# A change to a kernel

A Trainium2 kernel in raw Bass. Each change is traced through the code before it is run; then its result is given, and at the end why.

## The inputs

From the reference program:

~~~python
D_MODEL = 1024
BATCH = 1
SEQ = 256
DEPTH = 2
HEAD_DIM = 64
ROPE_THETA = 10000.0
NORM_EPS = 1e-6
Q_BLOCK = 128
D_FF = 2816
A_HEADS = 4
IDX_HEADS = 4
IDX_DIM = 64
DSA_TOPK_MAX = 256
B_HEADS = 4
MOBA_BLOCK = 256
MOBA_TOPK = 3
C_HEADS = 8
C_GROUPS = 2
C_REP = C_HEADS // C_GROUPS
CMP_BLOCK = 32
CMP_STRIDE = 16
CMP_HIDDEN = 128
SLC_BLOCK = 64
SLC_TOPN = 16
WINDOW = 512
FORCE_SCORE = 1e30
N_BRANCH = 3
A_WIDTH = A_HEADS * HEAD_DIM
B_WIDTH = B_HEADS * HEAD_DIM
C_WIDTH = C_HEADS * HEAD_DIM
IN_SIZES = (A_WIDTH, 2 * HEAD_DIM, IDX_HEADS * IDX_DIM, IDX_DIM, IDX_HEADS, 3 * B_WIDTH, C_WIDTH, 6 * C_GROUPS * HEAD_DIM, 3 * C_HEADS, N_BRANCH * D_MODEL)
IN_COLS = sum(IN_SIZES)
kernel_name = 'hybrid_dsa_moba_nsa_macaron'
_drawn_inputs = setup_inputs
def setup_inputs(seed: int = 0) -> dict:
    key = jax.random.key(seed)
    k = jax.random.split(key, 22)
    L, D = DEPTH, D_MODEL
    def nrm(kk, shape, fan_in):
        return jax.random.normal(kk, shape, jnp.float32) * (fan_in ** -0.5)
    def gain(kk, shape):
        return 1.0 + 0.05 * jax.random.normal(kk, shape, jnp.float32)
    cmp_in = CMP_BLOCK * HEAD_DIM
    return {
        'x': jax.random.normal(k[0], (BATCH, SEQ, D), jnp.float32),
        'ffn1_norm': gain(k[1], (L, D)),
        'ffn1_w_gate': nrm(k[2], (L, D, D_FF), D),
        'ffn1_w_up': nrm(k[3], (L, D, D_FF), D),
        'ffn1_w_down': nrm(k[4], (L, D_FF, D), D_FF),
        'mix_norm': gain(k[5], (L, D)),
        'w_in': nrm(k[6], (L, D, IN_COLS), D),
        'cmp_pos_k': 0.1 * jax.random.normal(k[7], (L, CMP_BLOCK, HEAD_DIM), jnp.float32),
        'cmp_w1_k': nrm(k[8], (L, cmp_in, CMP_HIDDEN), cmp_in),
        'cmp_w2_k': nrm(k[9], (L, CMP_HIDDEN, HEAD_DIM), CMP_HIDDEN),
        'cmp_pos_v': 0.1 * jax.random.normal(k[10], (L, CMP_BLOCK, HEAD_DIM), jnp.float32),
        'cmp_w1_v': nrm(k[11], (L, cmp_in, CMP_HIDDEN), cmp_in),
        'cmp_w2_v': nrm(k[12], (L, CMP_HIDDEN, HEAD_DIM), CMP_HIDDEN),
        'w_branch_a': nrm(k[13], (L, A_WIDTH, D), A_WIDTH),
        'w_branch_b': nrm(k[14], (L, B_WIDTH, D), B_WIDTH),
        'w_branch_c': nrm(k[15], (L, C_WIDTH, D), C_WIDTH),
        'w_out': nrm(k[16], (L, D, D), D),
        'ffn2_norm': gain(k[17], (L, D)),
        'ffn2_w_gate': nrm(k[18], (L, D, D_FF), D),
        'ffn2_w_up': nrm(k[19], (L, D, D_FF), D),
        'ffn2_w_down': nrm(k[20], (L, D_FF, D), D_FF),
        'final_norm': gain(k[21], (D,)),
    }
def setup_inputs(seed=0):
    import zlib
    import numpy as np
    out = dict(_drawn_inputs(seed))
    spreads = {}
    factors = {'cmp_pos_k': 8.0}
    for name, (base, spread) in spreads.items():
        noise = np.random.default_rng([zlib.crc32(name.encode()), seed]).standard_normal(out[name].shape)
        drawn = base * np.exp(spread * noise) if base else spread * noise
        out[name] = jnp.asarray(drawn.astype(out[name].dtype))
    for name, factor in factors.items():
        out[name] = (out[name] * factor).astype(out[name].dtype)
    return out
~~~

## The kernel

This version passes the check below. Parts that the changes do not touch are left out, as marked.

~~~python
from contextlib import ExitStack
import numpy as np
import concourse.bass as bass
from concourse import mybir
F32 = mybir.dt.float32
F32R = mybir.dt.float32r
BF16 = mybir.dt.bfloat16
ALU = mybir.AluOpType
ACT = mybir.ActivationFunctionType
AX_X = mybir.AxisListType.X
ds = bass.ds
P = 128
SEQ, D, DFF, DEPTH = 256, 1024, 2816, 2
NT = SEQ // P
KD = D // P
HD = 64
# ... lines 17 to 30 left out
SLAB = 2048
FSTEP = 256
NSTEP = DFF // FSTEP
FFN_SLABS = 3 * NSTEP
MIX_SLABS = 33
LAYER_SLABS = 2 * FFN_SLABS + MIX_SLABS
# ... lines 37 to 40 left out
NQB, NKB, NRB = 10, 8, 16
# ... lines 42 to 54 left out
SCORE_ORDER = [(1, 0), (0, 1), (3, 0), (2, 1), (1, 1), (0, 0), (3, 1), (2, 0)]
PAIRS = ["I", "C", "B", "S0", "W0", "S1", "W1", "A"]
ENDS = ["B", "W0", "W1", "A"]
SLOTS = [0, 1, 2, 3, 4, 5, 6, None, 7, None]
def pair_at(e):
    return SLOTS[e] if 0 <= e < len(SLOTS) else None
FIRST = [(0, 0, 1), (0, 1, 1), (0, 2, 1), (0, 3, 1), (1, 0, 1), (1, 1, 1), (1, 2, 2), (2, 0, 2), (2, 2, 2)]
PIECE = {p[:2]: n for n, p in enumerate([p for p in FIRST if p[1] + p[2] < 4])}
LAST_PIECE = {p[0]: p[1] for p in FIRST}
HEAD_COLS = {0: (0, 1), 2: (2, 3), 4: (4, 5), 5: (6, 7)}
X_PARTS = ((0, 256), (256, 256), (512, 512))
LAST_ORDER = [0, 2, 1, 3]
V_STEPS = 246
SETUP_WARM, SETUP_G = 1, 19
def build(nc, x_in, ffn1_w_gate, ffn1_w_up, ffn1_w_down, w_in, cmp_w1_k, cmp_w2_k, cmp_w1_v, cmp_w2_v,
          w_branch_a, w_branch_b, w_branch_c, w_out, ffn2_w_gate, ffn2_w_up, ffn2_w_down, final_norm,
          rows_dram, cos_t, sin_t, out):
    ctx = ExitStack()
    with ctx:
        def sb(name, shape, dt=F32):
            return ctx.enter_context(nc.sbuf_tensor(name, shape, dt))
        def sem(name):
            return ctx.enter_context(nc.semaphore(name))
        raw = sb("raw", [P, 3, SLAB])
        whi = sb("whi", [P, 3, SLAB], F32R)
        wlo = sb("wlo", [P, 3, SLAB], F32R)
        x = sb("x", [P, NT, D])
        ht_hi = sb("ht_hi", [P, KD, SEQ], F32R)
        ht_lo = sb("ht_lo", [P, KD, SEQ], F32R)
        at_hi = sb("at_hi", [P, 2, SEQ], F32R)
        at_lo = sb("at_lo", [P, 2, SEQ], F32R)
# ... lines 86 to 91 stand in the diff
        gate = gr[:, :].rearrange("p (t b c) -> p t b c", t=NT, b=3)
        rs = gr[:, 0:NT * NRB * P].rearrange("p (t b c) -> p t b c", t=NT, b=NRB)
        cmpm = gr[:, NT * NRB * P:NT * NRB * P + 1024].rearrange("p (v j c) -> p v j c", v=2, j=16)
        q_t = sb("q_t", [P, NQB, SEQ])
        k_t = sb("k_t", [P, NKB, SEQ])
        prob_all = sb("prob", [P, 2 * 1536])
        prob = prob_all[:, :].rearrange("p (b c) -> p b c", b=2)
        p_t = sb("p_t", [P, 3, 512])
        hid_rows = p_t[:, 2, 0:P]
        w1_k = sb("w1_k", [P, 1024])
        w1 = [[v.rearrange("p (j c) -> p j c", j=8) for v in halves] for halves in
              ((w1_k[:, :], gr[:, 512:1536]),
               (prob_all[:, 1024:2048], p_t[:, 0:2, :].rearrange("p f c -> p (f c)")))]
        pc_t = w1_k[:, 0:SEQ]
        sc_t = w1_k[:, SEQ:2 * SEQ]
        qn_t = prob[:, 1, 512:1536].rearrange("p (b c) -> p b c", b=4)
        bt_hi = sb("bt_hi", [P, 2, SEQ], F32R)
        bt_lo = sb("bt_lo", [P, 2, SEQ], F32R)
        cos_s = sb("cos_s", [P, NT, HD])
        sin_s = sb("sin_s", [P, NT, HD])
        rtmp = prob[:, 0, 0:NT * 8 * HD].rearrange("p (t h c) -> p t h c", t=NT, h=8)
        xg = gr[:, D:3 * D].rearrange("p (m c) -> p m c", m=4)
        last_ms = sb("last_ms", [P, 2 * NT])
        warm = sb("warm", [P, 1])
        ident = sb("ident", [P, P])
        ident_b = sb("ident_b", [P, P], BF16)
        fold = sb("fold", [P, 64])
        cmask = sb("cmask", [P, NT, SEQ])
        kmask_b = sb("kmask_b", [P, NT, CPAD], BF16)
        valid = sb("valid", [P, NT])
        hsel = sb("hsel", [P, 8])
# ... lines 123 to 144 left out
        v_blk = scr[:, 512:1024].rearrange("p (h c) -> p h c", h=8)
        ps = ctx.enter_context(nc.psum_tensor("ps", [P, 8, 512], F32))
        def gain(l, n, k):
            c = (n % 3 * DEPTH + l + n // 3) * KD + k
            return cols[:, c:c + 1]
        def pos_c(l, v):
            c = 3 * DEPTH * KD + (v * DEPTH + l) * 16
# ... lines 152 to 154 left out
        def w2v(l):
            return w2_all[:, l, 2, :]
        raw_in = [sem(f"raw_in{n}") for n in range(3)]
        hi_done = sem("hi_done")
        lo_done = sem("lo_done")
        slab_used = sem("slab_used")
        waited = sem("waited")
        x_in_sb = [sem(f"x_in{n}") for n in range(3)]
        ones_in = sem("ones_in")
        first_in = [sem(f"first_in{n}") for n in range(len(FIRST) - 3)]
        first_hi = sem("first_hi")
        head_ps = sem("head_ps")
        head_hi = sem("head_hi")
        first_lo = sem("first_lo")
        warmed = sem("warmed")
        rows_in = sem("rows_in")
        tables_in = sem("tables_in")
        setup_pe = sem("setup_pe")
        setup_v = sem("setup_v")
        setup_g = sem("setup_g")
        setup_w = sem("setup_w")
        w1_in = [sem(f"w1_in{v}") for v in range(2)]
        compressed_ps = sem("compressed_ps")
        x_new = sem("x_new")
        xt_ps = sem("xt_ps")
        hth = sem("hth")
        htl = sem("htl")
        ssq_done = sem("ssq_done")
        rstd_ready = sem("rstd_ready")
        sub_out = sem("sub_out")
# ... lines 185 to 190 stand in the diff
        fill_ps = sem("fill_ps")
        fill_a = sem("fill_a")
        v_step = sem("v_step")
        cg_done = sem("cg_done")
        cmp_ps = sem("cmp_ps")
        gelu_t = sem("gelu_t")
        gate_t = sem("gate_t")
        gate_ready = sem("gate_ready")
        sc_ps = sem("sc_ps")
        cscores_ps = sem("cscores_ps")
        cscores_out = sem("cscores_out")
        exp_done = sem("exp_done")
        exp_half = sem("exp_half")
        odd_done = sem("odd_done")
        pt_ps = sem("pt_ps")
        pt_a = sem("pt_a")
        o_ps = sem("o_ps")
        heads_hi = sem("heads_hi")
        ot_ps = sem("ot_ps")
        ot_h = sem("ot_h")
        y_ps = sem("y_ps")
        out_done = sem("out_done")
        last_msq = sem("last_msq")
        last_rstd = sem("last_rstd")
        xg_done = sem("xg_done")
        scaled_out = [sem(f"scaled_out{m}") for m in range(4)]
        at_step = {}
        def ends(l, f):
            return l == DEPTH - 1 and f == 1
        def first_bank(f):
# ... lines 221 to 227 left out
        def of(s):
            return s if isinstance(s, tuple) else (0, s)
# ... lines 230 to 234 left out
        def wait_used(eng, l, s):
            i, c = of(s)
            eng.wait_ge(slab_used, l * LAYER_SLABS + i * 3 + (c + 1 + 3))
# ... lines 238 to 250 left out
            if t == 0:
                return ps[:, 4, :].rearrange("p (j e c) -> p j e c", j=2, e=2)
            return ps[:, 2:4, :].rearrange("p e (j c) -> p j e c", j=2)
        def score_head(t, h):
            return score_views(t)[:, h // 2, h % 2, :]
        def prob_view(b, t):
            a, w = (0, P) if t == 0 else (512, SEQ)
            return prob[:, b, a:a + 4 * w].rearrange("p (h c) -> p h c", h=4)
        def heads_of(pair):
            if pair == "A":
                return QBLK["A"], KBLK["A"], 0, lambda h: A_V, A_Q
            if pair == "I":
                return QBLK["I"], KBLK["I"], 0, None, None
            if pair == "B":
                return QBLK["B"], KBLK["B"], 1, lambda h: B_V + h * HD, B_Q
            g = int(pair[1])
            v = C_VS if pair[0] == "S" else C_VW
            return QBLK["R"] + 2 * g, KBLK[pair[0]] + g, 0, lambda h: v + g * HD, C_Q + g * 4 * HD
        PT_FILLS = [(0, 0), (1, 0), (1, 1)]
        def fills_before(e):
            return 0 if e <= 1 else 1 + 3 * (e - 2)
        def pt_bank(e, f):
            return 6 if f == 1 else 4 if f == 2 and e >= 6 else 5
        PT_LAYER = fills_before(len(PAIRS))
        HID_T, K_OUT, V_OUT = slice(256, 320), slice(320, 352), slice(352, 416)
        def heads_bank(n):
            return 5 if n == 3 else 7
        def heads_parts(n):
            return ((at_hi, at_lo), (bt_hi, bt_lo), (ht_hi[:, 4:6, :], ht_lo[:, 4:6, :]),
                    (ht_hi[:, 6:8, :], ht_lo[:, 6:8, :]))[n]
        def products_to(e):
# ... lines 282 to 291 stand in the diff
        def fill_bank(f):
            return 4 + f % 4 if f < T1 else (4 + f - T1 - 2) if 2 <= f - T1 < 6 else 2 + (f - T1) % 2
        def copy_fill(copy, f):
            bank = fill_bank(f)
            if f >= len(FILLS):
                v = f - len(FILLS)
                for g in range(2):
                    src = ps[g * HD:(g + 1) * HD, bank, 0:SEQ]
                    copy(kvs[0:HD, v, g, :], src, 1.0)
                    copy(kvs[HD:P, v, g, 0:SEQ - 1], src[:, 1:SEQ], 1.0)
                return
            _, kind, b = FILLS[f]
            if kind == "pair":
                for g in range(2):
                    for half in range(2):
                        copy(k_t[half * HD:(half + 1) * HD, b + g, :], ps[g * HD:(g + 1) * HD, bank, 0:SEQ], 1.0)
                return
            into = qn_t if kind == "n" else k_t if kind == "k" else q_t
            copy(into[:, b:b + 2, :].rearrange("p b c -> p (b c)"), ps[:, bank, :], ATT_SCALE if kind in ("n", "qs") else 1.0)
        def load_x(eng, n):
            c0, w = X_PARTS[n]
            eng.dma_start(x[:, :, c0:c0 + w], x_in[:, :, c0:c0 + w].rearrange("a (t p) d -> p (a t) d", p=P))\
                .then_inc(x_in_sb[n], 16)
        def load_piece(eng, p, parts=(0, 1)):
            s, r0, nk = p
            v = raw[:, s, piece_cols(p)].rearrange("p (k c) -> p k c", k=nk)
            row, col = 512 * (s % 2) + r0 * P, FSTEP * (s // 2)
            done = first_in[PIECE[p[:2]]] if p[:2] in PIECE else raw_in[s]
            for j in parts:
                part = (ffn1_w_gate, ffn1_w_up)[j][ds(0, 1), ds(row, nk * P), ds(col, FSTEP)].rearrange("a (k p) c -> p (a k) c", p=P)
                eng.dma_start(v[:, :, j * FSTEP:(j + 1) * FSTEP], part).then_inc(done, 16)
# ... lines 323 to 333 left out
        def _(dve):
# ... lines 335 to 342 left out
            def convert(l, s, w=SLAB):
                wait_raw(dve, l, s)
                wait_hi(dve, l, s)
                i, c = of(s)
                wait_used(dve, l, (i, c - 3))
                n = slot(s)
                nc.vector.tensor_tensor(wlo[:, n, 0:w], raw[:, n, 0:w], whi[:, n, 0:w].bitcast(F32),
                                        ALU.subtract).then_inc(lo_done, 1)
            def convert_piece(p):
# ... lines 352 to 358 left out
                nc.vector.tensor_tensor(wlo[:, s, c], raw[:, s, c], whi[:, s, c].bitcast(F32), ALU.subtract)\
                    .then_inc(first_lo if p[:2] in PIECE else lo_done, 1)
            def prep(l, n, banks, blocks=range(4), cols_of=None):
                for k in cols_of or [2 * b + j for b in blocks for j in range(2)]:
                    if l == n == k == 0:
                        dve.wait_ge(head_hi, 1)
                    elif head_block(l, n, k // 2):
                        dve.wait_ge(hth, k + 1)
                    elif k % 2 == 0:
                        dve.wait_ge(hth, (l * 3 + n) * KD + k + 2)
                    src = turned_x(l, n, k, banks)
                    nc.vector.scalar_tensor_tensor(ht_lo[:, k, :], src, gain(l, n, k),
                                                   ht_hi[:, k, :].bitcast(F32), ALU.mult,
                                                   ALU.subtract).then_inc(htl, 1)
            def residual(l, n, bank0, factor, last_slab, banks=None):
                for g in range(4):
                    if g == 2 and banks:
                        convert(l, last_slab + 2)
                        prep(l, n + 1, banks, [0])
                    half, t = g // 2, g % 2
                    if g < 3:
                        dve.wait_ge(sub_out, (l * 3 + n) * 3 + g + 1)
                    else:
                        wait_used(dve, l, last_slab)
                    xv = x[:, t, half * 512:(half + 1) * 512]
                    nc.vector.scalar_tensor_tensor(xv, ps[:, bank0 + g, :], factor, xv, ALU.mult,
                                                   ALU.add).then_inc(x_new, 1)
                if banks:
                    prep(l, n + 1, banks, [1])
            def products(l, f, i):
# ... lines 389 to 403 stand in the diff
                    dve.wait_ge(head_ps, 1)
                    dve.wait_ge(setup_v, 1)
                    nc.vector.tensor_scalar(ht_hi[:, 0, :], turned_x(0, 0, 0, (2, 3)), gain(0, 0, 0), None, ALU.mult)\
                        .then_inc(head_hi, 1)
                    prep(l, n, (2, 3), cols_of=(0,))
                    for m, p in enumerate(FIRST):
                        convert_piece(p)
                        if m < 4:
                            if m != 1:
                                prep(l, n, (2, 3), cols_of=(m or 1,))
                        elif m < 6:
                            prep(l, n, (2, 3), [m - 2])
                    dve.wait_ge(setup_g, SETUP_G)
# ... lines 417 to 441 stand in the diff
                    dve.wait_ge(tables_in, TABLE_DMAS * 16)
                dve.wait_ge(proj_done, l * 12 + 2 * u + 2)
                for c0, nh, b0, part in ROPE[u]:
                    src = pr[:, :, c0:c0 + nh * HD].rearrange("p t (h c) -> p t h c", h=nh)
                    if nh == 1:
                        dst = rs[:, :, b0:b0 + 1, part * HD:part * HD + HD]
                    else:
                        dst = rs[:, :, b0:b0 + nh // 2, :].rearrange("p t b (e c) -> p t (b e) c", e=2)
                    tmp = rtmp[:, :, 0:nh, :]
                    cb = cos_s[:, :, :].unsqueeze(2).broadcast_to([P, NT, nh, HD])
                    sb_ = sin_s[:, :, :].unsqueeze(2).broadcast_to([P, NT, nh, HD])
                    own(l)
                    step(nc.vector.tensor_tensor(dst, src, cb, ALU.mult))
                    step(nc.vector.tensor_tensor(tmp[:, :, :, 0:32], src[:, :, :, 32:64], sb_[:, :, :, 0:32],
                                                 ALU.mult))
                    step(nc.vector.tensor_tensor(tmp[:, :, :, 32:64], src[:, :, :, 0:32], sb_[:, :, :, 32:64],
                                                 ALU.mult))
                    own(l)
                    step(nc.vector.tensor_tensor(dst, dst, tmp, ALU.add))
                at_step["rope", u] = count[0]
            def fill_out(l, f):
                dve.wait_ge(fill_ps, l * NFILL + f + 1)
                copy_fill(lambda o, i, k: step(nc.vector.tensor_scalar(o, i, k, None, ALU.mult)), f)
                at_step["fill", f] = count[0]
            def cmp_windows(l):
                dve.wait_ge(fill_a, l * 7 + 7)
                own(l)
                for v in range(2):
                    for g in range(2):
                        for a in range(2):
# ... lines 472 to 496 left out
            def compressed_out(l):
                dve.wait_ge(cmp_ps, l * 3 + 3)
                src = ps[:, 7, K_OUT].rearrange("p (g c) -> p g c", g=2)
                step(nc.vector.tensor_copy(kc_t[0:64, :, 0, :], src[0:64]))
                step(nc.vector.tensor_copy(kc_t[64:P, :, 1, :], src[64:P]), ("kc",))
# ... lines 502 to 527 left out
            def scaled(l, e, t):
                pair, b = PAIRS[e], e % 2
                own(l)
                if pair == "C":
                    dve.wait_ge(exp_done, l * 2 + 2)
                    src = prob[:, b, 0:256].rearrange("p (h c) -> p h c", h=16)
                    step(nc.vector.tensor_reduce(den[:, b, :], src, AX_X, ALU.add))
# ... lines 535 to 540 left out
                    step(nc.vector.tensor_tensor(src, src, rden[:, b, :].unsqueeze(2).broadcast_to([P, 16, CPAD]),
# ... lines 542 to 565 left out
            def heads_rest(l, n):
                dve.wait_ge(heads_hi, l * 4 + n + 1)
                hi, lo = (v[:, :, :].rearrange("p j c -> p (j c)") for v in heads_parts(n))
                step(nc.vector.tensor_tensor(lo, ps[:, heads_bank(n), :], hi.bitcast(F32), ALU.subtract), ("heads", n))
# ... lines 570 to 592 left out
            def gated(l, br, g):
# ... lines 594 to 602 left out
                else:
                    wait_used(dve, l, FFN_SLABS + (M_A, M_B, M_C + half)[br])
# ... lines 605 to 611 left out
            def turned_rest(l, n):
                k, bank = 2 * n, 4 + n
                dve.wait_ge(ot_h, l * 4 + n + 1)
                step(nc.vector.tensor_tensor(ht_lo[:, k:k + 2, :].rearrange("p k c -> p (k c)"), ps[:, bank, :],
                                             ht_hi[:, k:k + 2, :].rearrange("p k c -> p (k c)").bitcast(F32),
                                             ALU.subtract), ("turned", n))
            def mixer(l):
                S = FFN_SLABS
# ... lines 620 to 622 left out
                for m in range(2, 14):
                    convert(l, S + m, last_width.get(S + m, SLAB))
# ... lines 625 to 629 left out
                convert(l, S + 14)
# ... lines 631 to 638 left out
                convert(l, S + 15)
                hidden_rows(l)
                convert(l, S + 16)
# ... lines 642 to 644 left out
                convert(l, S + 17)
                rounds = [0, 0, 1, 1, 1, 1, 1, 3, 0, 0]
                done = 0
                for e in range(len(SLOTS)):
# ... lines 649 to 658 left out
                    if e > 0 and not late:
                        convert(l, S + 17 + e)
# ... lines 661 to 667 left out
                    if late:
                        convert(l, S + 17 + e)
# ... lines 670 to 672 left out
                convert(l, S + 27)
                for g in range(4):
                    gated(l, 1, g)
                convert(l, S + 28)
                gated(l, 0, 0)
                gated(l, 0, 1)
                convert(l, S + 29)
# ... lines 680 to 687 left out
                convert(l, S + 30)
                convert(l, S + 31)
                for n in range(2, 4):
                    turned_rest(l, n)
                for m in range(32, 34):
                    convert(l, S + m)
# ... lines 694 to 700 left out
            nc.vector.memset(scr[:, 0:256], float(np.uint32(0x3F803F80).view(np.float32))).then_inc(ones_in, 1)
# ... lines 702 to 809 left out
        def _(eng):
            eng.dma_start(rows[:, :], rows_dram).then_inc(rows_in, 16)
            load_piece(eng, FIRST[0], (1,))
            def convert(l, s, w=SLAB):
                wait_raw(eng, l, s)
                i, c = of(s)
                wait_used(eng, l, (i, c - 3))
                n = slot(s)
                nc.scalar.activation(whi[:, n, 0:w], raw[:, n, 0:w], ACT.Copy).then_inc(hi_done, 1)
            def convert_piece(p):
                s, c = p[0], piece_cols(p)
                if p[:2] in PIECE:
                    eng.wait_ge(first_in[PIECE[p[:2]]], 32)
                else:
                    wait_raw(eng, 0, s)
                nc.scalar.activation(whi[:, s, c], raw[:, s, c], ACT.Copy)\
                    .then_inc(first_hi if p[:2] in PIECE else hi_done, 1)
            def squares(p):
                for t in range(NT):
                    nc.scalar.activation(p_t[:, t, :].bitcast(BF16), x[:, t, :], ACT.Square,
                                         accum_out=ssq[:, t:t + 1]).then_inc(ssq_done, 1)
            def prep(l, n, banks, blocks=range(4), cols_of=None):
                for k in cols_of or [2 * b + j for b in blocks for j in range(2)]:
                    if l == n == k == 0:
                        eng.sem_inc(hth, 1)
                        continue
                    if head_block(l, n, k // 2) and k % 2 == 0:
                        eng.wait_ge(head_ps, k // 2 + 1)
                    else:
                        eng.wait_ge(xt_ps, (l * 3 + n) * 4 + k // 2 + 1)
                    src = turned_x(l, n, k, banks)
                    nc.scalar.activation(ht_hi[:, k, :], src, ACT.Copy,
                                         scale=gain(l, n, k)).then_inc(hth, 1)
                if 3 in blocks and cols_of is None:
                    squares(l * 3 + n)
            def silu(l, f, i, first):
                r, s0 = l * 2 + f, f * (FFN_SLABS + MIX_SLABS)
# ... lines 847 to 858 stand in the diff
                    for m, p in enumerate(FIRST):
                        convert_piece(p)
                        if m == 0:
                            eng.wait_ge(setup_v, 1)
                        if m in HEAD_COLS:
                            prep(l, n, (2, 3), cols_of=HEAD_COLS[m])
                        if m == 6:
                            squares(0)
                else:
                    prep(l, n, (2, 3) if f == 0 else (4, 5))
# ... lines 869 to 889 stand in the diff
                w = 512 if u < 5 else LASTU
                wait_used(eng, l, FFN_SLABS + (2 * u + 1 if u < 5 else 12))
                for t in range(NT):
                    nc.scalar.activation(pr[:, t, u * 512:u * 512 + w], ps[:, 2 * (u % 2) + t, 0:w], ACT.Copy,
                                         scale=rstd[:, t:t + 1]).then_inc(proj_done, 1)
            def gates(l, w):
                wait_used(eng, l, FFN_SLABS + 14 + 2 * w)
                for t in range(NT):
                    nc.scalar.activation(gate[:, t, w // 2, (w % 2) * 512:(w % 2 + 1) * 512], ps[:, t, :], ACT.Tanh,
                                         scale=hrstd[:, t:t + 1]).then_inc(gate_t, 1)
            def exps(l, e, before=None):
                pair, b = PAIRS[e], e % 2
                if pair == "I":
                    eng.wait_ge(sc_ps, l * len(PAIRS) + e + 1)
                    for t in range(NT):
                        o = prob_view(b, t).rearrange("p (j e) c -> p j e c", e=2)
                        ins = nc.scalar.activation(o, score_views(t), ACT.Relu, scale=IDX_SCALE)
                    ins.then_inc(exp_done, 1)
                    return
                wait_step(eng, l, ("max", e, 0))
                if pair == "C":
                    pv = prob[:, b, 0:256]
                    nc.scalar.activation(pv, pv, ACT.Exp).then_inc(exp_done, 1)
                    return
                if e == 2:
                    wait_step(eng, l, ("index", 1))
                for t in range(NT):
                    if t == 1:
                        wait_step(eng, l, ("max", e, 1))
                        if before is not None and before >= 2:
                            prob_out(l, before, 1)
# ... lines 921 to 927 left out
            def prob_out(l, e, f):
                eng.wait_ge(pt_ps, l * PT_LAYER + fills_before(e) + f + 1)
                if PAIRS[e] == "C":
                    nc.scalar.activation(pc_t, ps[:, pt_bank(e, f), 0:SEQ], ACT.Copy).then_inc(pt_a, 1)
# ... lines 932 to 934 left out
                nc.scalar.activation(p_t[:, f, :], ps[:, pt_bank(e, f), :], ACT.Copy).then_inc(pt_a, 1)
            def heads_out(l, n):
                eng.wait_ge(o_ps, l * 6 + products_to(PAIRS.index(ENDS[n])))
                if n >= 2:
                    wait_used(eng, l, FFN_SLABS + 24)
                hi = heads_parts(n)[0]
                nc.scalar.activation(hi[:, :, :].rearrange("p j c -> p (j c)"), ps[:, heads_bank(n), :],
                                     ACT.Copy).then_inc(heads_hi, 1)
            def turned(l, n):
                k, bank = 2 * n, 4 + n
                eng.wait_ge(ot_ps, l * 4 + n + 1)
                nc.scalar.activation(ht_hi[:, k:k + 2, :].rearrange("p k c -> p (k c)"), ps[:, bank, :],
                                     ACT.Copy).then_inc(ot_h, 1)
            def mixer(l):
                S = FFN_SLABS
                prep(l, 1, (2, 3))
                last_width = {S + m: nk * LASTU for m, _, nk in M_LAST}
                for m in range(2, 14):
                    convert(l, S + m, last_width.get(S + m, SLAB))
# ... lines 954 to 958 left out
                for f in range(0, NFILL, 2):
                    if f == T1 + 1:
                        convert(l, S + 14)
# ... lines 962 to 965 left out
                    copy_fill(lambda o, i, k: copied.append(nc.scalar.activation(o, i, ACT.Copy, scale=k)), f)
                    copied.pop().then_inc(fill_a, 1)
                    copied.clear()
                convert(l, S + 15)
                convert(l, S + 16)
# ... lines 971 to 974 left out
                convert(l, S + 17)
                warm_up(ACT.Exp)
                for e in range(len(SLOTS)):
# ... lines 978 to 984 left out
                    if k == 1:
                        eng.wait_ge(cscores_ps, l + 1)
                        nc.scalar.activation(sc_t, ps[:, 4, 0:SEQ], ACT.Copy).then_inc(cscores_out, 1)
                    if e > 0:
                        convert(l, S + 17 + e)
# ... lines 990 to 999 left out
                for m in range(27, 31):
                    convert(l, S + m)
                for n in range(2):
                    turned(l, n)
                convert(l, S + 31)
                for n in range(2, 4):
                    turned(l, n)
                for m in range(32, 35):
                    convert(l, S + m)
# ... lines 1009 to 1024 left out
            for m in (1, 2):
# ... lines 1026 to 1028 left out
                nc.scalar.activation(xg[:, m, :], xg[:, m, :], ACT.Copy, scale=rstd[:, t:t + 1])\
# ... lines 1030 to 1033 left out
        def _(pe):
# ... lines 1035 to 1041 left out
            def prep(l, n, banks, blocks=range(4)):
                for b in blocks:
# ... lines 1044 to 1047 left out
                    if b >= 2:
                        pe.wait_ge(htl, (l * 3 + n) * KD + 2 * (b - 1))
# ... lines 1050 to 1056 left out
            def by_pieces(l, s, kk, k, first, banks, wh, wl, start, stop):
# ... lines 1058 to 1068 left out
                kinds = [(ht_hi, wh), (ht_hi, wl), (ht_lo, wh)]
# ... lines 1070 to 1080 left out
            def wide(l, s, k0, nk, banks, width, kstart, kstop, first=False, n=0, between={}, pieces=False):
# ... lines 1082 to 1085 left out
                for kk in range(nk):
# ... lines 1087 to 1092 left out
                    if first:
                        pe.wait_ge(htl, (l * 3 + n) * KD + k + 1)
                    for t in range(NT):
                        ins = three(ps[:, banks[t], 0:width], ht_hi[:, k, t * P:(t + 1) * P],
                                    ht_lo[:, k, t * P:(t + 1) * P], wv[:, kk, :], wr[:, kk, :],
                                    k == kstart, k == kstop)
                ins.then_inc(slab_used, 1)
            def tall(l, s, hi, lo, k0, bank0, start, stop, signal=None, between={}, bank_of=lambda g: g,
# ... lines 1101 to 1104 left out
                for g in order:
# ... lines 1106 to 1108 left out
                    for j in range(2):
                        ins = three(ps[:, bank0 + bank_of(g), :], hi[:, k0 + j, t * P:(t + 1) * P],
                                    lo[:, k0 + j, t * P:(t + 1) * P], wv[:, j, half * 512:(half + 1) * 512],
# ... lines 1112 to 1116 left out
            def gate_up(l, f, i, first=False, between={}):
                r, s0 = l * 2 + f, f * (FFN_SLABS + MIX_SLABS)
                if not first:
                    pe.wait_ge(act_done, r * (2 * NSTEP) + i * 2)
                for a in range(2):
                    s = s0 + a if first else s0 + 3 * i - 1 + a if isinstance(i, int) else (i, s0 - 1 + a)
                    b = first_bank(f) if first else 0
                    head = l == f == 0 and first
                    wide(l, s, 4 * a, 4, (b, b + 1), 512, 0, KD - 1, first, 2 * f,
                         between if a == 0 else {}, head)
            def turn(l, f, i):
                r = l * 2 + f
                pe.wait_ge(act_done, r * (2 * NSTEP) + i * 2 + 2)
                for j in range(2):
                    for t in range(NT):
                        ins = nc.tensor.transpose(ps[:, 2, j * SEQ + t * P:j * SEQ + (t + 1) * P],
                                                  act[:, t, j * P:(j + 1) * P], ident[:, :])
                ins.then_inc(at_ps, 1)
            def down(l, f, i, s, start=False, between={}, order=range(4)):
                pe.wait_ge(atl, (l * 2 + f) * NSTEP + i + 1)
                if isinstance(i, int) and i == NSTEP - 1:
                    tall(l, s, ht_hi, ht_lo, KD - 2, 4, False, True, sub_out, between, order=order)
                else:
                    tall(l, s, at_hi, at_lo, 0, 4, start, False, None, between)
            def ffn(l, f):
                s0, last = f * (FFN_SLABS + MIX_SLABS), NSTEP - 1
                banks = (2, 3) if f == 0 else (4, 5)
                if f == l == 0:
                    prep(l, 0, banks, [0])
                    idle_matmuls(2)
                    gate_up(l, f, 0, True, {1: lambda: prep(0, 0, banks, [1]), 3: lambda: prep(0, 0, banks, [2, 3])})
# ... lines 1148 to 1161 stand in the diff
                    n = 2 * f + 1
                    down(l, f, last, s0 + FFN_SLABS - 1, between={3: lambda: prep(l, n, (2, 3), [0])})
                    prep(l, n, (2, 3), [1])
                else:
                    down(l, f, last, s0 + FFN_SLABS - 1, order=LAST_ORDER)
            def fill(l, f):
                bank = fill_bank(f)
                last = next((g for g in range(f - 1, -1, -1) if fill_bank(g) == bank), None)
                if last is not None:
                    if last % 2:
                        wait_step(pe, l, ("fill", last))
                    else:
                        pe.wait_ge(fill_a, l * 7 + last // 2 + 1)
                for j in range(len(FILLS[f][0]) if f < len(FILLS) else 1):
                    for t in range(NT):
                        cols_out = slice(j * SEQ + t * P, j * SEQ + (t + 1) * P)
                        if f < len(FILLS):
                            b = FILLS[f][0][j]
                            src = rs[:, t, b, :] if b < NRB else \
                                pr[:, t, C_Q + (b - NRB) * P:C_Q + (b - NRB + 1) * P]
                        else:
                            c0 = C_KC if f == len(FILLS) else C_VC
                            src = pr[:, t, c0:c0 + P]
                        ins = nc.tensor.transpose(ps[:, bank, cols_out], src, ident[:, :])
                ins.then_inc(fill_ps, 1)
            def compress(l):
                for v in range(2):
                    pe.wait_ge(w1_in[v], (l + 1) * 32)
                for j in range(8):
                    for half in range(2):
# ... lines 1192 to 1269 left out
            def branch_c(l, half, between=None):
                s = FFN_SLABS + M_C + half
# ... lines 1272 to 1274 left out
                for t in range(NT):
# ... lines 1276 to 1280 left out
                    for k in range(4):
                        hi, lo = (bt_hi[:, k, tc], bt_lo[:, k, tc]) if k < 2 else (ht_hi[:, 2 + k, tc], ht_lo[:, 2 + k, tc])
                        ins = three(ps[:, g, :], hi, lo, wv[:, k, :], wr[:, k, :], k == 0, k == 3)
# ... lines 1284 to 1293 left out
            def mixer(l):
                S = FFN_SLABS
                for u in range(5):
# ... lines 1297 to 1299 left out
                    for a in range(2):
                        wide(l, S + 2 * u + a, 4 * a, 4, banks, 512, 0, KD - 1, u == 0, 1,
                             {2: lambda: prep(l, 1, (2, 3), [2, 3])} if u == a == 0 else {})
                pe.wait_ge(proj_done, l * 12 + 8)
                for m, k0, nk in M_LAST:
                    wide(l, S + m, k0, nk, (2, 3), LASTU, 0, KD - 1)
# ... lines 1306 to 1310 left out
                wide(l, S + 13, 0, 4, (0, 1), 512, 0, KD - 1)
# ... lines 1312 to 1315 left out
                wide(l, S + 14, 4, 4, (0, 1), 512, 0, KD - 1)
# ... lines 1317 to 1329 left out
                for e in range(len(SLOTS)):
# ... lines 1331 to 1346 left out
                    wide(l, S + 15 + e, 4 * (e % 2), 4, (0, 1), 512, 0, KD - 1, between=between)
# ... lines 1348 to 1350 left out
                tall(l, S + M_B, at_hi, at_lo, 0, 0, True, True, y_ps,
                     {2: lambda: pe.wait_ge(gate_t, l * 12 + 12)}, bank_of=y_bank)
                wait_step(pe, l, ("heads", 3))
                tall(l, S + M_A, ht_hi, ht_lo, 6, 4, True, True, y_ps)
                branch_c(l, 0)
                branch_c(l, 1, lambda: turn_z(l, 0, 1))
                for a in range(4):
# ... lines 1358 to 1360 left out
                    if a == 0:
                        tall(l, S + 29, ht_hi, ht_lo, 0, 0, True, False, None,
                             {2: lambda: wait_step(pe, l, ("gated", 2, 2)),
                              3: lambda: wait_step(pe, l, ("gated", 2, 3))})
                    elif a < 3:
                        tall(l, S + 29 + a, ht_hi, ht_lo, 2 * a, 0, False, False)
                    else:
                        tall(l, S + 32, ht_hi, ht_lo, 6, 0, False, True, sub_out,
                             {3: lambda: prep(l, 2, (4, 5), [0])})
                prep(l, 2, (4, 5), [1])
            def idle_matmuls(n):
                z = scr[:, 0:256].bitcast(BF16)
# ... lines 1373 to 1385 left out
        def _(sp):
            def load(l, s, parts):
# ... lines 1388 to 1390 left out
                for dst, src in parts:
                    sp.dma_start(dst, src).then_inc(raw_in[slot(s)], 16)
# ... lines 1393 to 1412 left out
            def ffn(l, f, wg, wu, wd):
                s0 = f * (FFN_SLABS + MIX_SLABS)
                i0 = 1
                if l == f == 0:
                    load_first()
                    load_gate_up(l, s0 + 3, wg, wu, 1, FSTEP)
                    load_halves(l, s0 + 4, wd, 0, 2, 0, D)
                    i0 = 2
                else:
                    for a in range(2):
                        load_gate_up(l, s0 + a, wg, wu, a, 0)
                with sp.Fori(i0, NSTEP) as i:
                    for a in range(2):
                        load_gate_up(l, (i, s0 - 1 + a), wg, wu, a, i * FSTEP)
                    load_halves(l, (i, s0 + 1), wd, i * FSTEP - FSTEP, 2, 0, D)
                if l == f == 0:
                    for dst, src in table_loads():
                        sp.dma_start(dst, src).then_inc(tables_in, 16)
                load_halves(l, s0 + FFN_SLABS - 1, wd, DFF - FSTEP, 2, 0, D)
                if ends(l, f):
# ... lines 1433 to 1435 left out
            def mixer(l):
                S = FFN_SLABS
# ... lines 1438 to 1440 left out
                sp.wait_ge(slab_used, l * LAYER_SLABS + FFN_SLABS + 3)
# ... lines 1442 to 1490 left out
~~~

## The check

Each version is built for the chip and then run in the instruction-level simulator with its race detector on. The run must end, and the outputs must be finite and agree with the reference within bounds. A version can fail by a data race, a semaphore race, a deadlock, NaN or inf, wrong values, a read of memory that it has not written, or a refusal by the build. The simulator fills memory that was never written with NaN and refuses most reads of bytes that still belong to an earlier tile.

## Change 1, to the kernel above

~~~diff
--- before.py
+++ after.py
@@ -86,6 +86,7 @@
         scr = sb("scr", [P, 4 * SEQ])
         sg = scr[:, 0:512].rearrange("p (t c) -> p t c", t=NT)
         act = scr[:, 512:1024].rearrange("p (t c) -> p t c", t=NT)
+        act_t = scr[:, 0:512].rearrange("p (j c) -> p j c", j=2)
         kvs = scr[:, :].rearrange("p (v g c) -> p v g c", v=2, g=2)
         pr = sb("proj", [P, NT, NPROJ])
         gr = sb("gates", [P, NT * 3 * D])
@@ -185,6 +186,7 @@
         silu_done = sem("silu_done")
         act_done = sem("act_done")
         at_ps = sem("at_ps")
+        act_turned = sem("act_turned")
         ath = sem("ath")
         atl = sem("atl")
         proj_done = sem("proj_done")
@@ -282,10 +284,20 @@
             return e - 1
         def y_bank(g):
             return (g + 2) % 4
+        def by_pe(l, f, i):
+            return isinstance(i, int) and (i == NSTEP - 1 or l == f == i == 0)
+        def wait_turned(eng, l, f, i):
+            r = l * 2 + f
+            if by_pe(l, f, i):
+                eng.wait_ge(at_ps, r + 2 if i else 1)
+            else:
+                eng.wait_ge(act_turned, r * (NSTEP - 1) + i)
+        def turned_product(l, f, i):
+            return ps[:, 2, :].rearrange("p (j c) -> p j c", j=2) if by_pe(l, f, i) else act_t
         def act_parts(i):
             if isinstance(i, int) and i == NSTEP - 1:
-                return [h[:, KD - 2:KD, :].rearrange("p j c -> p (j c)") for h in (ht_hi, ht_lo)]
-            return [h[:, :, :].rearrange("p j c -> p (j c)") for h in (at_hi, at_lo)]
+                return [h[:, KD - 2:KD, :] for h in (ht_hi, ht_lo)]
+            return [h[:, :, :] for h in (at_hi, at_lo)]
         PT_ACT = 1 + 3 * (len(PAIRS) - 2)
         def acts_before(e):
             return 0 if e <= 1 else 1 + 3 * (e - 2)
@@ -389,15 +401,21 @@
                 r = l * 2 + f
                 for t in range(NT):
                     dve.wait_ge(silu_done, r * (2 * NSTEP) + i * 2 + t + 1)
-                    if not (isinstance(i, int) and i == 0):
-                        dve.wait_ge(at_ps, r * NSTEP + i)
                     bank = t + (first_bank(f) if isinstance(i, int) and i == 0 else 0)
                     nc.vector.scalar_tensor_tensor(act[:, t, :], ps[:, bank, FSTEP:2 * FSTEP], rstd[:, t:t + 1],
                                                    sg[:, t, :], ALU.mult, ALU.mult).then_inc(act_done, 1)
+            def turn_product(l, f, i):
+                dve.wait_ge(act_done, (l * 2 + f) * (2 * NSTEP) + i * 2 + 2)
+                src = act.rearrange("p t (j c) -> p t j c", j=2)
+                dst = act_t.rearrange("p j (t c) -> p t j c", t=NT)
+                for a in range(0, P, 32):
+                    for q in range(0, P, 32):
+                        ins = nc.vector.transpose(dst[q:q + 32, :, :, a:a + 32], src[a:a + 32, :, :, q:q + 32])
+                ins.then_inc(act_turned, 1)
             def act_rest(l, f, i):
                 dve.wait_ge(ath, (l * 2 + f) * NSTEP + i + 1)
                 hi, lo = act_parts(i)
-                nc.vector.tensor_tensor(lo, ps[:, 2, :], hi.bitcast(F32), ALU.subtract).then_inc(atl, 1)
+                nc.vector.tensor_tensor(lo, turned_product(l, f, i), hi.bitcast(F32), ALU.subtract).then_inc(atl, 1)
             def ffn(l, f):
                 n, s0 = 2 * f, f * (FFN_SLABS + MIX_SLABS)
                 if f == l == 0:
@@ -417,25 +435,29 @@
                 else:
                     prep(l, n, (2, 3) if f == 0 else (4, 5), [2, 3])
                     convert(l, s0 + 2)
+                if not l == f == 0:
+                    convert(l, s0 + 3)
                 dve.wait_ge(rstd_ready, (l * 3 + n) * 3 + 3)
                 products(l, f, 0)
-                convert(l, s0 + 3)
+                if l == f == 0:
+                    convert(l, s0 + 3)
+                else:
+                    turn_product(l, f, 0)
+                convert(l, s0 + 4)
                 act_rest(l, f, 0)
-                def one(i, end=False):
-                    r, c = (0, 3 * i) if isinstance(i, int) else (i, 0)
-                    convert(l, (r, s0 + c + 1))
-                    convert(l, (r, s0 + c + 2))
+                last = NSTEP - 1
+                with dve.Fori(1, last) as i:
+                    convert(l, (i, s0 + 2))
                     products(l, f, i)
-                    if isinstance(i, int):
-                        act_rest(l, f, i)
-                    if not end:
-                        convert(l, (r, s0 + c + 3))
-                    if not isinstance(i, int):
-                        act_rest(l, f, i)
-                with dve.Fori(1, NSTEP - 1) as i:
-                    one(i)
-                one(NSTEP - 1, ends(l, f))
+                    turn_product(l, f, i)
+                    convert(l, (i, s0 + 3))
+                    convert(l, (i, s0 + 4))
+                    act_rest(l, f, i)
+                convert(l, s0 + 3 * last + 2)
+                products(l, f, last)
+                act_rest(l, f, last)
                 if not ends(l, f):
+                    convert(l, s0 + 3 * last + 3)
                     residual(l, n, 4, 0.5, s0 + FFN_SLABS - 1, (2, 3))
             def rope(l, u):
                 if u == 0:
@@ -847,12 +869,14 @@
                 wait_used(eng, l, s0 + 1 if first else s0 + 3 * i if isinstance(i, int) else (i, s0))
                 for t in range(NT):
                     if not first:
-                        eng.wait_ge(act_done, r * (2 * NSTEP) + i * 2 + t - 1)
+                        eng.wait_ge(atl, r * NSTEP + i)
                     nc.scalar.activation(sg[:, t, :], ps[:, t + (first_bank(f) if first else 0), 0:FSTEP], ACT.Silu,
                                          scale=rstd[:, t:t + 1]).then_inc(silu_done, 1)
             def act_round(l, f, i):
-                eng.wait_ge(at_ps, (l * 2 + f) * NSTEP + i + 1)
-                nc.scalar.activation(act_parts(i)[0], ps[:, 2, :], ACT.Copy).then_inc(ath, 1)
+                wait_turned(eng, l, f, i)
+                if not isinstance(i, int):
+                    wait_used(eng, l, (i, f * (FFN_SLABS + MIX_SLABS) + 1))
+                nc.scalar.activation(act_parts(i)[0], turned_product(l, f, i), ACT.Copy).then_inc(ath, 1)
             def ffn(l, f):
                 n, s0 = 2 * f, f * (FFN_SLABS + MIX_SLABS)
                 if f == l == 0:
@@ -869,21 +893,26 @@
                     convert(l, s0 + 2)
                 if f == 1:
                     warm_up(ACT.Silu)
+                if not l == f == 0:
+                    convert(l, s0 + 3)
                 eng.wait_ge(rstd_ready, (l * 3 + n) * 3 + 3)
                 silu(l, f, 0, True)
-                convert(l, s0 + 3)
+                if l == f == 0:
+                    convert(l, s0 + 3)
+                convert(l, s0 + 4)
                 act_round(l, f, 0)
-                def one(i, end=False):
-                    r, c = (0, 3 * i) if isinstance(i, int) else (i, 0)
-                    convert(l, (r, s0 + c + 1))
-                    convert(l, (r, s0 + c + 2))
+                last = NSTEP - 1
+                with eng.Fori(1, last) as i:
+                    convert(l, (i, s0 + 2))
                     silu(l, f, i, False)
-                    if not end:
-                        convert(l, (r, s0 + c + 3))
+                    convert(l, (i, s0 + 3))
+                    convert(l, (i, s0 + 4))
                     act_round(l, f, i)
-                with eng.Fori(1, NSTEP - 1) as i:
-                    one(i)
-                one(NSTEP - 1, ends(l, f))
+                convert(l, s0 + 3 * last + 2)
+                silu(l, f, last, False)
+                if not ends(l, f):
+                    convert(l, s0 + 3 * last + 3)
+                act_round(l, f, last)
                 if not ends(l, f):
                     convert(l, s0 + FFN_SLABS + 1)
             def project_out(l, u):
@@ -1148,14 +1177,13 @@
                 else:
                     gate_up(l, f, 0, True, {2: lambda: prep(l, 2 * f, banks, [2, 3])})
                 wide(l, s0 + 2, 0, 4, (0, 1), 512, 0, KD - 1, pieces=l == f == 0)
-                turn(l, f, 0)
+                if by_pe(l, f, 0):
+                    turn(l, f, 0)
                 wide(l, s0 + 3, 4, 4, (0, 1), 512, 0, KD - 1)
                 down(l, f, 0, s0 + 4, start=True)
-                turn(l, f, 1)
                 with pe.Fori(2, last) as i:
                     gate_up(l, f, i)
                     down(l, f, i - 1, (i, s0 + 1))
-                    turn(l, f, i)
                 gate_up(l, f, last)
                 down(l, f, last - 1, s0 + 3 * last + 1, between={2: lambda: turn(l, f, last)})
                 if not ends(l, f):
~~~

### Trace

1. The hunks in order, with NSTEP = 11, last = 10, FFN_SLABS = 33, MIX_SLABS = 33, s0 = 0 or 66.
- `act_t` is a new view of `scr[:, 0:512]`, the same bytes as `sg`. `act` stays at 512:1024.
- `act_turned` is a new semaphore.
- `by_pe`, `wait_turned` and `turned_product` choose PSUM bank 2 or `act_t`. `act_parts` now returns 3-D views.
- DVE: `products` loses its `at_ps` wait, `turn_product` adds 16 transposes, and `act_rest` takes its source from `turned_product`.
- DVE `ffn`: converts are regrouped and the loop body is rewritten.
- ACT: `silu` waits on `atl`; `act_round` waits through `wait_turned` and on `slab_used`; `ffn` is regrouped.
- PE: `turn` remains for r = 0, i = 0 and for i = 10.

2. Does the transpose give the layout that PE gave? The source is `act[a+p, t, j*128+q+c]`, a slice [32,2,2,32]. The destination view `"p j (t c) -> p t j c"` puts it at `act_t[q+c, j, t*128+a+p]`. PE's `turn` puts `act[p, t, j*128+c]` at row c, column `j*SEQ + t*P + p`, which is the same place. The Trainium skill's Vector engine page gives the DVE transpose as independent 32x32 blocks. Each instruction has 32 partitions and four runs of 32, so four blocks, each moved between quadrants by the start partitions. The 4 by 4 loop over a and q covers all 512 columns on all 128 rows. There is one SBUF input, so the two-input quadrant hazard does not arise. Operands are three free dimensions and fp32 on both sides. The skill does not state whether the builder limits this operand form, so a small doubt remains.

3. Shapes of the rest: `act_parts` gives [128,2,256] for `at_*` and for `ht_*[:, 6:8, :]`; `ps[:, 2, :]` rearranged is [128,2,256] and so is `act_t`. With `act_t` the subtract reads two SBUF tensors, both from partition 0. Legal.

4. `act_turned` counts. r = 0 increments for i = 1..9, nine in all. r = 1 increments for i = 0..9, reaching 10 at i = 0 and 19 at i = 9. The wait is `r * (NSTEP - 1) + i`: r = 0, i = 1 waits 1; i = 9 waits 9; r = 1, i = 0 waits 10; r = 2, i = 0 waits 20, and 19 + 1 = 20. Exact throughout.

5. `at_ps` counts. r = 0: 1 after turn(0), 2 after turn(10). Then r = 1, 2, 3 reach 3, 4, 5. The wait is 1, or r + 2, so 2, 3, 4, 5. Exact. Only PE increments it.

6. Does `act_t` overwrite `sg` while it is still read? `turn_product` waits `act_done >= r*22 + 2i + 2`, the completion of both products, each of which reads `sg`. Those products waited `silu_done`, so the ACT writes are complete too. This also gives the completion wait for reading `act` on the same engine.

7. Does the next `silu` overwrite `act_t` early? It waits `atl >= r*NSTEP + i`, which is `act_rest(i-1)`: r = 0, i = 1 waits 1; i = 10 waits 10. `act_rest` waited `ath`, so the ACT read is also over. The removed `act_done` wait is implied, because `products(i-1)` precedes `act_rest(i-1)` by waits.

8. Does `products(i)` write `act` before it has been turned? The old `at_ps` wait is gone. Path for r = 0, i = 1: PE turn(0) -> `at_ps` 1 -> `act_round(0)` -> `ath` -> `act_rest(0)` -> `atl` 1 -> `silu(1)` -> `silu_done` -> `products(1)`. For other trips `act_turned` stands in place of `at_ps`. For r + 1, i = 0, PE's read in turn(10) precedes `ath`, on which DVE waited in `act_rest(10)`. Ordered.

9. Does `act_round(i)` overwrite `at_hi` under `down(i-1)`? Formerly `turn(i)` followed `down(i-1)` on PE. Now the line is `wait_used(eng, l, (i, f * (FFN_SLABS + MIX_SLABS) + 1))`, slab s0 + 3i + 1. `down(0)` uses slab s0+4, and i = 1 gives s0+4. In the PE loop `down(l, f, i - 1, (i, s0 + 1))` is the same index for i = 2..9. `at_lo` follows through `ath`. For i = 10 the target is `ht_hi[6:8]`, last read by `gate_up(10)`. turn(10) is issued after it, and the Trainium skill's TensorE page has matmuls completing in program order, so `at_ps` covers it. For i = 0 of a later ffn, `silu(first)` waited slab s0+1, past all earlier readers of `at_hi`.

10. The only signal of the 16 transposes is on the last. They are on one engine, which the skill describes as strict FIFO, and they write disjoint blocks; the increment fires on completion of the last. This is the same shape as `ins.then_inc` after a run of ACT instructions in `exps`. The simulator's treatment is not printed for DVE, so a little risk stays.

11. Slab coverage. DVE and ACT for r > 0: 2, 3, 4, then i = 1: 5, 6, 7; i = 5: 17, 18, 19; i = 9: 29, 30, 31; then 32, and 33 if not the end. `residual` takes s0+34 on DVE, and ACT takes `s0 + FFN_SLABS + 1` = s0+34. No slab is missed or repeated. Slot formulas are partly left out, but s0 is a multiple of 3 and slabs are the old ones.

12. Deadlock by hand, r = 1. Convert s0+3 waits used s0, which `gate_up` first gives without a product. Convert s0+4 waits used s0+1, likewise. DVE does `turn_product(0)` before convert s0+4; ACT converts s0+4 before `act_round(0)`. Both proceed, `atl` rises, and `down(0)` uses slab 4.
- i = 1: convert 5 waits used 2, `silu` waits used 3 and `atl`, convert 6 waits used 3, convert 7 waits used 4, which is `down(0)`, already enabled.
- PE i = 2: `gate_up(2)` waits `act_done` for `products(1)` and slabs 5, 6. `down(1)` needs slab 7 and `atl` for i = 1, both from DVE trip 1.
- i = 9: convert 31 waits used 28, which is `down(8)`, enabled by `act_rest(8)`.
- Last: convert 32 waits used 29, from `gate_up(10)` a = 0, enabled by `products(9)`. ACT converts 33 on used 30, then waits turn(10), which sits inside `down(9)` and needs `products(10)` only.
No cycle. For r = 0, `act_round(0)` waits turn(0), after the wide on slab 2, already converted.

13. PSUM. The `down(0)` start overwrites banks 4 to 7; `atl` for i = 0 follows the first products and silu reads, wherever `first_bank` places them. Bank 2 at turn(10): earlier readers were `act_rest(0)` in r = 0, ordered by `down(0)`'s `atl` wait, prep readers in r = 2, ordered by `htl`, and the mixer's `residual` in r = 1 and 3, ordered by `x_new`.

14. Of the other users of `scr`, `idle_matmuls` reads `scr[:, 0:256]` before the first gate_up, ahead of any silu. `kvs` in the mixer comes after the last products and after turn(10), as ordered by `ath` and `atl`.

15. Forecast: every removed wait has a chain in its place and the counts are exact. The riskiest new access is the `at_hi` write in `act_round`, closed by the `wait_used` on slab 3i+1. What remains is acceptance of the multi-dimensional DVE transpose. A pass is expected.

Verdict before the run: it passes the check (chance of passing: 84 in 100).

### Result

The version passed the check. It also gave the right result on a Trainium2 chip.

## Why change 1 passed

A near version deadlocked:

~~~text
DeadlockException: Deadlock detected!
simulate(): machine quiescent with 6 timeline(s) still parked — deadlock:
  Core 0: DVE waits for ACT, ACT waits for DVE.
  The program has branches, so an instruction said to be still to come may never run.
  Core 0: DVE is stuck at I-177 (TensorTensor, kernel.py:418): ath (Sem142) is 1 and must be >= 2. ACT I-2119 (Activation, kernel.py:879) would add 1, but comes 1 instruction after I-2118, where ACT is stuck; 10 more instructions would add to it.
[cut]
~~~

From that version to this one:

~~~diff
--- before.py
+++ after.py
@@ -292,5 +292,5 @@
                 eng.wait_ge(at_ps, r + 2 if i else 1)
             else:
-                eng.wait_ge(act_turned, r * (NSTEP - 1) + i + (0 if r == 0 else -1) + 1)
+                eng.wait_ge(act_turned, r * (NSTEP - 1) + i)
         def turned_product(l, f, i):
             return ps[:, 2, :].rearrange("p (j c) -> p j c", j=2) if by_pe(l, f, i) else act_t
~~~

The place most easily broken is the count on `act_turned`. `by_pe` sends i = 10, and i = 0 of round 0, through PE and `at_ps`. So round 0 gives `act_turned` nine increments (i = 1 to 9), and each later round gives ten (i = 0 to 9). `eng.wait_ge(act_turned, r * (NSTEP - 1) + i)` asks for 1 to 9 in round 0 and 10 to 19 in round 1, exactly the value after the matching `turn_product`.

The near version added `(0 if r == 0 else -1) + 1`. That is 0 for later rounds but 1 for round 0, so `act_round` at i = 1 asked for 2. Only the next trip's `turn_product` gives the second increment, and DVE must first pass `act_rest` at i = 1.

The message shows DVE there: `ath` "is 1 and must be >= 2". The Activation that would raise it, I-2119, comes right after I-2118, where ACT is stuck. I-2118 is likely the `act_turned` wait, as the printed part does not name its semaphore.

The deciding rule comes from the code: a wait in a DVE/ACT handshake may ask only for increments issued before the other engine blocks on work that comes behind this wait. Reuse of `sg` as `act_t` is kept safe by the `act_done` wait in `turn_product` and, on the way back, by `eng.wait_ge(atl, r * NSTEP + i)`.

The trace in hindsight. The forecast was right. Step 4 decided it: it counted nine increments in round 0 and ten in each later round, and matched them to the waits 1, 9, 10 and 20. That is the count which the near version breaks. Step 12 supplied the order between DVE and ACT.

The doubts in steps 2 and 10 are settled by the build, the simulator pass and the right result on the chip: the multi-dimensional transpose is accepted, and one increment on the last of 16 transposes was enough here.

Step 11 leaned on slot formulas that are left out. Step 13 leaned on `first_bank`, whose body is left out. Step 14 leaned on the one printed call of `idle_matmuls`.

To carry over. When part of a loop's trips moves to a new semaphore, recount its increments per round with the exempted trips removed, and check the first wait of round 0 as well as the first wait of round 1. A wait that is one too high deadlocks if the missing increment lies behind the other engine's wait on this one.
